# A change to a kernel

A Trainium2 kernel in raw Bass. Each change is traced through the code before it is run; then its result is given, and at the end why.

## The inputs

From the reference program:

~~~python
D_MODEL = 1024
BATCH = 1
SEQ = 512
DEPTH = 1
CHUNK = 64
Q_BLOCK = 128
PLE_DIM = 256
D_MIX = D_MODEL
D_ATTN = D_MIX // 2
D_CONV = D_MIX - D_ATTN
N_HEADS_A = 4
HEAD_DIM_V = D_ATTN // N_HEADS_A
HEAD_DIM_QK = HEAD_DIM_V // 2
CONV_WIDTH = 3
N_IN_PARTS = 8
D_IN = 4 * D_ATTN + 4 * D_CONV
EPS = 1e-6
SUBLN_EPS = 1e-5
N_META = 16
MLA_HEADS = 8
MLA_Q_RANK = 384
MLA_KV_RANK = 256
MLA_NOPE = 128
MLA_ROPE = 64
MLA_V = 128
ROPE_HALF = MLA_ROPE // 2
ROPE_THETA = 10000.0
GLA_HEADS = 4
GLA_DK = D_MODEL // 2
GLA_DV = D_MODEL
GLA_HK = GLA_DK // GLA_HEADS
GLA_HV = GLA_DV // GLA_HEADS
GLA_GATE_RANK = 16
GLA_TAU = 16.0
GLA_CHUNK = 16
PEER_HEADS = 8
PEER_NKEYS = 128
PEER_EXPERTS = PEER_NKEYS * PEER_NKEYS
PEER_QDIM = 256
PEER_HALF = PEER_QDIM // 2
PEER_TOPK = 16
PEER_BLOCK = 16
SPLITS = (MLA_Q_RANK, MLA_KV_RANK, MLA_ROPE, GLA_DK, GLA_DK, GLA_DV, GLA_GATE_RANK, GLA_DV, D_MODEL, D_MODEL)
_drawn_inputs = setup_inputs
def setup_inputs(seed=0):
    out = dict(first_inputs(seed))
    for name, value in second_inputs(seed + 1).items():
        if name != "x":
            out[name + "_2"] = value
    return out
def setup_inputs(seed=0):
    import zlib
    import numpy as np
    out = dict(_drawn_inputs(seed))
    spreads = {}
    factors = {'lambda_k1': 2.709,
     'lambda_q2': 2.903,
     'subln_gain': 3.712,
     'post_norm_gain': 2.822,
     'ple_norm_gain': 4.058,
     'norm_mix_2': 3.971,
     'mla_q_norm_2': 8.0,
     'mla_kv_norm_2': 8.0,
     'qn_nope_2': 8.0,
     'qn_pe_2': 8.0,
     'kn_nope_2': 8.0,
     'kn_pe_2': 8.0,
     'gla_b_a_2': 3.8,
     'gla_norm_2': 22.13,
     'norm_ffn_2': 25.768}
    for name, (base, spread) in spreads.items():
        noise = np.random.default_rng([zlib.crc32(name.encode()), seed]).standard_normal(out[name].shape)
        drawn = base * np.exp(spread * noise) if base else spread * noise
        out[name] = __import__('jax').numpy.asarray(drawn.astype(out[name].dtype))
    for name, factor in factors.items():
        out[name] = (out[name] * factor).astype(out[name].dtype)
    return out
~~~

## The kernel

This version passes the check below. Parts that the changes do not touch are left out, as marked.

~~~python
from contextlib import ExitStack
import numpy as np
import concourse.bass as bass
from concourse import mybir
F32 = mybir.dt.float32
BF16 = mybir.dt.bfloat16
F32R = mybir.dt.float32r
U32 = mybir.dt.uint32
ALU = mybir.AluOpType
ACT = mybir.ActivationFunctionType
AX_X = mybir.AxisListType.X
P = 128
D = 1024
KD = D // P
T = 512
TT = T // P
META = 16
TM = T + META
# ... lines 19 to 26 left out
ROPE = 64
SCALE_M = (128 + ROPE) ** -0.5
HG = 4
HK = 128
HV = 256
TAU = 16.0
LEVELS = [64, 32, 16, 8, 4, 2, 1]
HP = 8
# ... lines 35 to 56 left out
for _name, _n in (("pre", 8), ("mix", 8), ("subln", 1), ("conv", 12), ("post", 8), ("ple", 8), ("qnorm", 3),
                  ("kvnorm", 2), ("qn", 1), ("kn", 1), ("qp", 1), ("kp", 1), ("ba", 4), ("gnorm", 2),
                  ("ffn", 8), ("lam", 4), ("eps", 1), ("subeps", 1)):
    VEC[_name] = (_at, _n)
# ... lines 61 to 68 stand in the diff
           + [(f"gk{h}", 8, 128, True) for h in range(HG)] + [("ga0", 8, 16, True)]
# ... lines 70 to 77 stand in the diff
WN = {w[0]: n for n, w in enumerate(WEIGHTS)}
WAT = {}
# ... lines 80 to 89 left out
def psum_jobs():
    jobs = [("lam",), ("ss", "n1")]
# ... lines 92 to 120 left out
    for u in range(len(UNITS_M)):
        jobs.append(("MT", u))
        if u + 2 < len(UNITS_M):
            jobs.append(("MS", u + 2))
        if u in SIDE_M:
            jobs.append(SIDE_M[u])
# ... lines 127 to 142 stand in the diff
    jobs.append(("ss", "ffn"))
    jobs += [("pq", 0)]
    for h in range(HP):
        if h + 1 < HP:
            jobs.append(("pq", h + 1))
        jobs.append(("ps", h))
# ... lines 149 to 168 left out
def build(nc, A):
    ctx = ExitStack()
    with ctx:
        def sb(name, shape, dt=F32):
            return ctx.enter_context(nc.sbuf_tensor(name, shape, dt))
        def sem(name):
            return ctx.enter_context(nc.semaphore(name))
        def both(name, shape):
            with nc.sbuf_tensor(name, shape, F32) as wide:
                pass
            return wide, sb(name + "_parts", shape, F32R)
        wring, wparts = both("wring", [P, (NW + NU) * WSLOT])
        cst = sb("cst", [P, NCONST])
        vec = sb("vec", [P, NVEC])
        resid, h_upper = both("resid", [P, KD, TM])
        normed_x, h_lower = both("normed_x", [P, KD, TM])
        sqbuf = sb("sqbuf", [P, KD * TM])
# ... lines 186 to 192 stand in the diff
            return cst[:, at + a:at + (n if b is None else b)]
        def V(name, i=0):
            at, _ = VEC[name]
            return vec[:, at + i:at + i + 1]
        def view(start, *dims):
            n = int(np.prod(dims))
            assert start + n <= AREA, (start, dims)
            flat = area[:, start:start + n]
            if len(dims) == 1:
                return flat
# ... lines 203 to 208 stand in the diff
        sq_hi = sqbuf[:, 2112:4224]
        qT = view(0, 4, T)
        kT = view(2048, 4, T)
        v_tok = view(4096, TT, 512)
        zaT = view(6144, 4, T)
# ... lines 214 to 219 stand in the diff
        pin = view(20488, 2, T)
        cT = sqbuf[:, 2112:4160].rearrange("p (a b) -> p a b", a=4)
        mixedT = view(0, KD, T)
# ... lines 223 to 238 left out
        gv = view(4160, TT, 1024)
        gvm = view(8256, 1024)
        oT = view(9280, KD, T)
# ... lines 242 to 248 left out
        attT = sqbuf[:, 3680:3680 + T]
        state = view(19584, TT, HV)
# ... lines 251 to 257 stand in the diff
        sc = view(2048, HP, 2 * TT, P)
        at = 10240
# ... lines 260 to 302 left out
        weights_split = sem("weights_split")
        part_rounded = sem("part_rounded")
# ... lines 305 to 310 stand in the diff
        squares = sem("squares")
        rooted = sem("rooted")
# ... lines 313 to 315 left out
        lam_ready = sem("lam_ready")
# ... lines 317 to 324 stand in the diff
        mprobs = sem("mprobs")
# ... lines 326 to 332 left out
        kd_exp = sem("kd_exp")
# ... lines 334 to 341 stand in the diff
        hot = sem("hot")
# ... lines 343 to 367 left out
        def pair(key):
            n = JOB[key] % NPAIR
            return ps[:, 2 * n:2 * n + 2, :]
        def flat(key):
            return pair(key).rearrange("p a b -> p (a b)")
        def when_filled(eng, key):
            eng.wait_ge(filled[JOB[key] % NPAIR], JOB[key] // NPAIR + 1)
        def when_emptied(eng, key):
            eng.wait_ge(emptied[JOB[key] % NPAIR], JOB[key] // NPAIR + 1)
        def fills(ins, key):
            ins.then_inc(filled[JOB[key] % NPAIR], 1)
        def empties(ins, key):
            ins.then_inc(emptied[JOB[key] % NPAIR], 1)
# ... lines 381 to 394 left out
        def _(sp):
# ... lines 396 to 400 left out
            for g, (name, k, n, _) in enumerate(WEIGHTS):
                before = WEIGHTS[g - NW][0] if g >= NW else None
# ... lines 403 to 419 left out
                if before == "za1":
                    sp.dma_start(xs, A["xT"]).then_inc(x_in, 16)
                if before == "tb3":
                    sp.wait_ge(x2_stored, 64)
                    sp.dma_start(xs, A["x2"]).then_inc(x2_in, 16)
# ... lines 425 to 477 left out
        def _(pe):
            def claim(key):
                if JOB[key] >= NPAIR:
                    n = JOB[key] - NPAIR
                    pe.wait_ge(emptied[n % NPAIR], n // NPAIR + 1)
# ... lines 483 to 485 left out
            def project(key, name, tiles, src, k_tiles, width=T):
                claim(key)
                arrived(name)
                out = flat(key)
                w = W(name)
                for a, m in enumerate(tiles):
                    for at, n in ((0, T), (T, META)) if width == TM else ((0, T),):
                        for k in range(k_tiles):
                            mm = pe.matmul(out[:, a * 512 + at:a * 512 + at + n], w[:, k, m * P:(m + 1) * P],
                                           src[:, k, at:at + n], start=(k == 0), stop=(k == k_tiles - 1))
                fills(mm, key)
            def split_arrived(name):
                pe.wait_ge(weights_split, SPLIT.index(name) + 1)
                return W_parts(name)
            def three(out, a_parts, b_parts, first, last):
                (a_up, a_low), (b_up, b_low) = a_parts, b_parts
                pe.matmul(out, a_up, b_up, start=first, stop=False)
                pe.matmul(out, a_up, b_low, start=False, stop=False)
                return pe.matmul(out, a_low, b_up, start=False, stop=last)
            def h_parts(k, a, n):
                return h_upper[:, k, a:a + n], h_lower[:, k, a:a + n]
            def project_h(key, width=T, rows=P, ready=None):
                name = f"{key[0]}{key[1]}"
                claim(key)
                up, low = split_arrived(name)
                out = flat(key)
                tiles = max(1, WEIGHTS[WN[name]][2] // P)
                for m in range(tiles):
                    for at, n in ((0, T), (T, META)) if width == TM else ((0, T),):
                        for k in range(KD):
                            if ready is not None and m == 0 and at == 0:
                                pe.wait_ge(h_ready, ready + k + 1)
                            d = slice(m * P, m * P + rows)
# ... lines 519 to 524 stand in the diff
                up, low = split_arrived(name)
                for a, t in enumerate(tiles):
                    n = P if t < TT else META
                    for k in range(KD):
                        mm = three(flat(key)[0:n, a * 256:a * 256 + 256], h_parts(k, t * P, n),
                                   (up[:, k, :], low[:, k, :]), k == 0, k == KD - 1)
                fills(mm, key)
            def tokens(key, name, tiles, src, k_tiles, col0, width):
# ... lines 533 to 603 left out
            for u, (h, i) in enumerate(UNITS_A):
# ... lines 605 to 608 left out
                fills(mm, ("T", u))
                if u + 2 < len(UNITS_A):
                    scores_a(u + 2)
                if side:
                    g, m = side.pop(0)
                    project_h((g, m))
                if u:
                    outputs_a(u - 1)
# ... lines 617 to 634 stand in the diff
            project_h(("ckv", 0), TM)
            project_h(("ckv", 1), TM)
            project_h(("kpe", 0), TM)
# ... lines 638 to 640 left out
            claim(("rot", "kpe"))
# ... lines 642 to 711 left out
            for u, (h, i) in enumerate(UNITS_M):
# ... lines 713 to 717 left out
                fills(pe.transpose(flat(("MT", u))[0:META, 512:640], mp[:, u % 3, nk:nk + META], ident), ("MT", u))
                if u + 2 < len(UNITS_M):
                    scores_m(u + 2)
                if u in SIDE_M:
                    side_m(*SIDE_M[u])
# ... lines 723 to 733 stand in the diff
                    mm = pe.matmul(flat(("z", h))[:, a:a + n], wa2_sb[:, h * P:(h + 1) * P], gaT[0:16, a:a + n],
                                   start=True, stop=True)
                fills(mm, ("z", h))
            def level(h, n):
                key = ("lev", h, n)
                claim(key)
# ... lines 740 to 746 left out
            def gate_quarter(h, q):
# ... lines 748 to 751 left out
                up, low = split_arrived(f"ta{h}") if q == 0 else W_parts(f"ta{h}")
# ... lines 753 to 757 left out
            def output_quarter(h, q):
                key = ("oa", h)
                m = q // 2
                if q == 0:
                    claim(key)
                    arrived(f"oa{h}")
                for k in range(4 * (q % 2), 4 * (q % 2) + 4):
                    mm = pe.matmul(pair(key)[:, m, :], W(f"oa{h}")[:, k, m * P:(m + 1) * P], ya[:, k, :],
                                   start=(k == 0), stop=(k == KD - 1))
                if q == 3:
# ... lines 768 to 773 stand in the diff
                level(h, 1)
                gate_quarter(h, 1)
# ... lines 776 to 779 left out
                if h + 1 < HG:
# ... lines 781 to 806 left out
                claim(key)
# ... lines 808 to 810 left out
                for e in range(2):
                    for c in range(TT):
                        pe.matmul(pair(key)[:, e, c * P:(c + 1) * P], gv[:, c, h * HV + e * P:h * HV + (e + 1) * P],
                                  attT[:, c * P:(c + 1) * P], start=True, stop=False)
# ... lines 815 to 831 stand in the diff
                project(("pq", h), f"pq{h}", (0, 1), hs, KD)
            query(0)
            for h in range(HP):
                if h + 1 < HP:
                    query(h + 1)
                key = ("ps", h)
                claim(key)
                when_emptied(pe, ("pq", h))
# ... lines 840 to 916 left out
        def _(act):
# ... lines 918 to 922 left out
            def copy_out(key, dst, src, func=ACT.Copy, scale=1.0):
                when_filled(act, key)
                empties(act.activation(dst, src, func, scale=scale), key)
            def square(name, dst, src):
# ... lines 927 to 930 left out
                act.activation(dst, src, ACT.Square).then_inc(squared, 1)
            def root(name, width, eps="eps"):
                k = NORM[name]
                if k >= 2:
                    act.wait_ge(normed, k - 1)
                when_filled(act, ("ss", name))
                r = rt[:, k % 2, 0:width]
                empties(act.activation(r, flat(("ss", name))[:, 0:width], ACT.Ln, bias=V(eps),
                                       scale=1.0 / NORMS[k][1]), ("ss", name))
                when_emptied(act, ("ss", name))
                act.activation(r, r, ACT.Exp, scale=-0.5).then_inc(rooted, 1)
            def square_two(name, m, src, width=T):
# ... lines 943 to 946 left out
                act.activation(dst, src, ACT.Square).then_inc(squares, 1)
# ... lines 948 to 953 left out
            def round_h(turn, name, width):
                for k in range(KD):
                    if k < KD - 1:
                        act.wait_ge(norm_part, (KD - 1) * turn + k + 1)
                    else:
                        act.wait_ge(normed, NORM[name] + 1)
                    act.activation(h_upper[:, k, 0:width], normed_x[:, k, 0:width], ACT.Copy).then_inc(h_rounded_k, 1)
# ... lines 961 to 965 left out
            for m in range(2):
                copy_out(("v", m), v_tok[:, :, 256 * m:256 * m + 256],
                         flat(("v", m)).rearrange("p (t n) -> p t n", t=TT))
            def exps_a(u):
# ... lines 970 to 973 left out
                for m in range(2):
# ... lines 975 to 980 stand in the diff
            side = [(g, m) for g in ("c", "u", "zc", "b", "za") for m in (0, 1)]
            exps_a(0)
            exps_a(1)
            for u, (h, i) in enumerate(UNITS_A):
# ... lines 985 to 987 left out
                copy_out(("T", u), pT_sb[:, u % 2, 0:nk], flat(("T", u))[:, 0:nk])
                if side:
# ... lines 990 to 994 left out
                    if g == "za":
                        copy_out((g, m), zaT[:, 2 * m:2 * m + 2, :], pair((g, m)), ACT.Silu)
# ... lines 997 to 1001 left out
            when_emptied(act, ("O", len(UNITS_A) - 1))
# ... lines 1003 to 1010 stand in the diff
                copy_out(("wo", m), mixedT[:, 2 * m:2 * m + 2, :], pair(("wo", m)))
            root("post", T)
            for m in range(4):
# ... lines 1014 to 1019 stand in the diff
            for m in range(4):
                act.wait_ge(x2_ready, m + 1)
                square_two("mix", m, resid[:, 2 * m:2 * m + 2, :], TM)
            root("mix", TM)
# ... lines 1024 to 1073 left out
            for u, (h, i) in enumerate(UNITS_M):
# ... lines 1075 to 1081 left out
                if u in SIDE_M:
                    g, m = key = SIDE_M[u]
                    if g == "gq":
                        copy_out(key, gq[:, 2 * m:2 * m + 2, :], pair(key), scale=HK ** -0.5)
                    elif g == "gk":
                        copy_out(key, gk[:, m, :], flat(key)[:, 0:TM])
                    else:
                        copy_out(key, gaT[0:16, :], flat(key)[0:16, 0:TM])
                if u:
                    copy_m(u - 1)
# ... lines 1092 to 1101 stand in the diff
                when_filled(act, key)
                if h:
# ... lines 1104 to 1107 left out
                empties(act.activation(b, flat(key)[:, 0:TM], ACT.Abs, bias=V("ba", h)), key)
                when_emptied(act, key)
# ... lines 1110 to 1115 stand in the diff
                if h:
                    when_filled(act, ("go", h - 1))
# ... lines 1118 to 1120 left out
                for n, s in enumerate(LEVELS):
# ... lines 1122 to 1127 left out
                    if n == 3:
# ... lines 1129 to 1131 left out
                        empties(act.activation(gate_a[:, h % 2, :, :], pair(("ta", h)), ACT.Sigmoid), ("ta", h))
# ... lines 1133 to 1137 left out
                    when_filled(act, ("st", h - 1, TT - 1))
                act.activation(kdt[0:META, TT, :], flat(key)[0:META, 512:640], ACT.Copy)
# ... lines 1140 to 1161 stand in the diff
            root("ffn", T)
            act.wait_ge(normed, NORM["ffn"] + 1)
            act.activation(h_hl[0], hs, ACT.Copy).then_inc(h_rounded, 1)
            def query(h):
                if h >= 2:
                    when_filled(act, ("ps", h - 2))
                copy_out(("pq", h), pq[:, 2 * (h % 2):2 * (h % 2) + 2, :], pair(("pq", h)))
# ... lines 1169 to 1173 left out
            def round_early(g):
                act.wait_ge(u_in, 16 * g + 16)
                when_filled(act, ("pre", g - 2, 1) if g >= 2 else ("pq", HP - 1))
                act.activation(early_u_hl[g % 2][0], u_raw, ACT.Copy).then_inc(u_rounded, 1)
# ... lines 1178 to 1189 left out
            def copy_tokens(n, i):
                dst = stage[:, n % 2, :].rearrange("p (j t) -> p t j", t=HALF)
                for q in range(4):
                    act.wait_ge(spread, 4 * (4 * n + i) + q + 1)
                    act.activation(dst[:, bass.ds(16 * i + 4 * q, 4), :],
                                   ps[:, q, :].rearrange("p (t j) -> p t j", t=4), ACT.Copy).then_inc(copied, 1)
            def round_u(g, s):
                act.wait_ge(u_in, 16 * g + 16)
                at_least(act, pre_done, EG * (g - EARLY) - EG)
                act.activation(u_hl[s][0], u_raw, ACT.Copy).then_inc(u_rounded, 1)
            def round_v(g, s):
                act.wait_ge(v_in, 16 * g + 16)
                at_least(act, out_done, KD * g - KD)
                act.activation(v_hl[s][0], v_raw, ACT.Copy).then_inc(v_rounded, 1)
# ... lines 1204 to 1211 left out
            def round_coef(g, s, j, src):
                act.wait_ge(coef_mult, EG * g + j + 1)
                act.activation(c_hl[s][0][:, j, :], src[:, j, :], ACT.Copy).then_inc(coef_rounded, 1)
# ... lines 1215 to 1248 left out
        def _(dve):
# ... lines 1250 to 1257 left out
            def scale_by(dst, src, gain, r, last=None):
                ins = dve.scalar_tensor_tensor(dst, src, gain, r, ALU.mult, ALU.mult)
# ... lines 1260 to 1267 left out
            dve.tensor_tensor(small[:, 0:2], vec[:, VEC["lam"][0]:VEC["lam"][0] + 2],
                              vec[:, VEC["lam"][0] + 2:VEC["lam"][0] + 4], ALU.mult).then_inc(lam_ready, 1)
# ... lines 1270 to 1275 left out
            def split_norm(turn, name, gain, width):
                r = inverse(name, width)
                def lower(k):
                    dve.wait_ge(h_rounded_k, KD * turn + k + 1)
                    dve.tensor_tensor(h_lower[:, k, 0:width], normed_x[:, k, 0:width], h_upper[:, k, 0:width],
                                      ALU.subtract).then_inc(h_ready, 1)
                for k in range(KD):
                    ins = dve.scalar_tensor_tensor(normed_x[:, k, 0:width], resid[:, k, 0:width], V(gain, k), r,
# ... lines 1284 to 1289 left out
            def stats_a(u):
# ... lines 1291 to 1295 left out
                for m in range(2):
                    ins = dve.scalar_tensor_tensor(probs[:, u % 3, m, 0:nk], C("dist", T - nk, T), -SLOPES[h] / SCALE_A,
# ... lines 1298 to 1301 left out
                dve.tensor_scalar(st[:, 2:4], st[:, 0:2], -SCALE_A, None, ALU.mult).then_inc(stats_ready, 1)
            def combine_a(u):
# ... lines 1304 to 1309 left out
                link(dve.reciprocal(st[:, 6:8], st[:, 4:6]))
                link(dve.tensor_scalar(weights_p[:, u % 2, 0:nk], probs[:, u % 3, 1, 0:nk], st[:, 7:8], small[:, 4:5],
# ... lines 1312 to 1317 stand in the diff
                    link(dve.tensor_scalar(dst, gT[:, a, 0:T], V("conv", a), None, ALU.mult))
                    link(dve.scalar_tensor_tensor(dst, gT[:, a, 1:T + 1], V("conv", 4 + a), dst, ALU.mult, ALU.add))
                    link(dve.scalar_tensor_tensor(dst, gT[:, a, 2:T + 2], V("conv", 8 + a), dst, ALU.mult, ALU.add))
            side = [(g, m) for g in ("c", "u", "zc", "b", "za") for m in (0, 1)]
# ... lines 1322 to 1325 left out
            for u in range(len(UNITS_A)):
# ... lines 1327 to 1330 left out
                if side:
                    g, m = side.pop(0)
                    if g == "u":
                        when_filled(dve, (g, m))
                        when_emptied(dve, ("c", m))
                        empties(dve.tensor_tensor(gT[:, 2 * m:2 * m + 2, 2:T + 2], cT[:, 2 * m:2 * m + 2, :],
                                                  pair((g, m)), ALU.mult), (g, m))
# ... lines 1338 to 1340 left out
                    if g == "b":
                        when_filled(dve, (g, m))
                        when_emptied(dve, ("zc", m))
                        sz = szT[:, 2 * m:2 * m + 2, :]
# ... lines 1345 to 1351 stand in the diff
                scale_by(mx, mx, V("subln"), r, True)
# ... lines 1353 to 1364 stand in the diff
                link(dve.tensor_tensor(sg, sg, eT[:, 2 * m:2 * m + 2, :], ALU.mult))
                when_filled(dve, ("pg", 3))
                x = resid[:, 2 * m:2 * m + 2, 0:T]
                dve.tensor_tensor(x, x, sg, ALU.add).then_inc(x2_ready, 1)
# ... lines 1369 to 1377 left out
            def rope(n, key, dst, turned, cos, sin, tmp):
# ... lines 1379 to 1384 left out
                dve.tensor_tensor(dst, dst, tmp, ALU.add).then_inc(roped, 1)
# ... lines 1386 to 1394 left out
            def copy_part(name):
                dst, src, _ = part(name)
# ... lines 1397 to 1412 left out
            def stats_m(u):
# ... lines 1414 to 1420 left out
                dve.tensor_scalar(st[:, 1:2], st[:, 0:1], -SCALE_M, None, ALU.mult).then_inc(neg_max, 1)
            stats_m(0)
            stats_m(1)
            def probs_m(u):
# ... lines 1425 to 1428 left out
                dve.tensor_scalar(mp[:, u % 3, 0:n], mp[:, u % 3, 0:n], st[:, 3:4], None, ALU.mult).then_inc(mprobs, 1)
# ... lines 1430 to 1435 left out
            def level_difference(h, n):
# ... lines 1437 to 1439 left out
                dve.tensor_tensor(wl[n % 2].rearrange("p (b x) -> p b x", x=2 * s), b, mid,
                                  ALU.subtract).then_inc(level_diff, 1)
# ... lines 1442 to 1444 left out
            def choose(h, n):
                key = ("lev", h, n)
                when_filled(dve, key)
                src = flat(key)[:, 0:T].rearrange("p (c t) -> p c t", c=TT)
# ... lines 1449 to 1456 left out
            def cumulate(h):
# ... lines 1458 to 1460 left out
                dve.tensor_tensor_scan(b, C("reset"), la, 0.0, ALU.mult, ALU.add).then_inc(cumulated, 1)
            cumulate(0)
            for h in range(HG):
# ... lines 1464 to 1470 left out
                dve.tensor_tensor(qb, qb, gq[:, h, :], ALU.mult).then_inc(qb_ready, 1)
                for n in range(1, 8):
# ... lines 1473 to 1478 left out
                    dve.tensor_tensor(kl[n % 2][:, 0:T], gk[:, h, 0:T], wl[n % 2], ALU.mult).then_inc(level_qk, 1)
# ... lines 1480 to 1491 left out
                dve.tensor_tensor(kl[0][:, T:TM], b[:, TM - 1:TM].to_broadcast([P, META]), b[:, T:TM],
                                  ALU.subtract).then_inc(kd_diff, 1)
                choose(h, 7)
                dve.wait_ge(kd_exp, h + 1)
                dve.tensor_tensor(kl[0], kl[0], gk[:, h, :], ALU.mult).then_inc(kd_ready, 1)
# ... lines 1497 to 1503 left out
                for c in range(TT):
                    key = ("st", h, c)
                    when_filled(dve, key)
                    src = flat(key)[:, 0:HV]
                    if c == 0:
                        empties(dve.tensor_copy(state[:, 0, :], src), key)
                    else:
                        when_emptied(dve, ("st", h, c - 1))
                        empties(dve.scalar_tensor_tensor(state[:, c, :], state[:, c - 1, :], dec[:, c - 1:c], src,
                                                         ALU.mult, ALU.add), key)
            for h in range(HG):
                r = inverse(f"g{h}", T)
                for e in range(2):
                    scale_by(oT[:, 2 * h + e, :], oT[:, 2 * h + e, :], V("gnorm", e), r, e == 1)
            dve.wait_ge(normed, NORM[f"g{HG - 1}"] + 1)
# ... lines 1519 to 1534 stand in the diff
                x = resid[:, 2 * m:2 * m + 2, 0:T]
                empties(dve.tensor_tensor(x, x, pair(("w2", m)), ALU.add), ("w2", m))
            when_emptied(dve, ("w2", 3))
            big_norm("ffn", "ffn", normed_x, resid)
            dve.wait_ge(h_rounded, 1)
            dve.tensor_tensor(h_hl[1], hs, h_hl[0], ALU.subtract).then_inc(h_split, 1)
# ... lines 1541 to 1554 left out
            for h in range(HP):
# ... lines 1556 to 1558 left out
                for lo, hi, at, n in ((0, 4, 0, TOPK), (4, TOPK, CA, 4)):
                    ins = dve.tensor_tensor(cand[:, :, at:at + (hi - lo) * n].rearrange("p t (a b) -> p t a b", b=n),
# ... lines 1561 to 1565 left out
                ins = dve.tensor_tensor(ent[:, :, 2, heads], best, best[:, :, 0:1].to_broadcast([P, TT, TOPK]),
# ... lines 1567 to 1596 left out
            for t in range(TT):
                e3 = ent[:, t, 2, :].rearrange("p (h k) -> p h k", h=HP)
                ins = dve.tensor_tensor(e3, e3, bsum[:, t, :].unsqueeze(2).to_broadcast([P, HP, TOPK]), ALU.mult)
# ... lines 1600 to 1609 left out
            def split_u(g, s):
                dve.wait_ge(u_rounded, g + 1)
                dve.tensor_tensor(u_hl[s][1], u_raw, u_hl[s][0], ALU.subtract).then_inc(u_split, 1)
            def split_v(g, s):
                dve.wait_ge(v_rounded, g + 1)
                dve.tensor_tensor(v_hl[s][1], v_raw, v_hl[s][0], ALU.subtract).then_inc(v_split, 1)
# ... lines 1616 to 1618 left out
            def coefs(g, s, turn, src=None):
                dve.wait_ge(g_in[s], 16 * turn)
                src = coef if src is None else src
                def multiply(j):
# ... lines 1623 to 1625 left out
                    dve.tensor_tensor(c, c, gslot[s][:, :, j, :], ALU.mult).then_inc(coef_mult, 1)
                def split(j):
                    dve.wait_ge(coef_rounded, EG * g + j + 1)
                    dve.tensor_tensor(c_hl[s][1][:, j, :], src[:, j, :], c_hl[s][0][:, j, :],
                                      ALU.subtract).then_inc(coef_done, 1)
# ... lines 1631 to 1635 left out
            def add(g):
                at_least(dve, added, KD * g)
                for m in range(KD):
                    dve.wait_ge(out_done, KD * g + m + 1)
                    x = resid[:, m, 0:T]
                    dve.tensor_tensor(x, x, ps[:, 4 + m % 4, :], ALU.add).then_inc(added, 1)
# ... lines 1642 to 1661 left out
        def _(pool):
            pool.wait_ge(first_consts, 32)
            for i, name in enumerate(SPLIT):
# ... lines 1665 to 1669 left out
                up, low = W_parts(name)
                nc.gpsimd.tensor_tensor(up, W(name), C("ones", 0, 1).unsqueeze(1).to_broadcast([P, k, n]),
                                        ALU.mult).then_inc(part_rounded, 1)
                pool.wait_ge(part_rounded, i + 1)
                nc.gpsimd.tensor_tensor(low, W(name), up, ALU.subtract).then_inc(weights_split, 1)
            def weigh(step):
                for q in range(4):
                    pool.wait_ge(hot_n1, 4 * step + q + 1)
                    one = oneA[:, 4 * q:4 * q + 4, :]
                    nc.gpsimd.tensor_tensor(one, one, entT[:, 2, bass.ds(16 * step + 4 * q, 4)].unsqueeze(2)
                                            .to_broadcast([P, 4, P]), ALU.mult).then_inc(hot, 1)
            for g in range(EARLY + 1):
                pool.wait_ge(u_rounded, g + 1)
                nc.gpsimd.tensor_tensor(early_u_hl[g % 2][1], u_raw, early_u_hl[g % 2][0],
                                        ALU.subtract).then_inc(u_split, 1)
# ... lines 1685 to 1691 left out
def tables():
# ... lines 1693 to 1701 left out
    for m in range(P):
        low = m % ROPE < ROPE // 2
# ... lines 1704 to 1725 left out
def kernel(**inputs):
# ... lines 1727 to 1730 left out
    def cols(a):
# ... lines 1732 to 1756 left out
    w1, w2 = x["w_in"][0], x["w_in_2"][0]
    part = {}
    def cut(name, m, width=256):
# ... lines 1760 to 1807 left out
~~~

## The check

Each version is built for the chip and then run in the instruction-level simulator with its race detector on. The run must end, and the outputs must be finite and agree with the reference within bounds. A version can fail by a data race, a semaphore race, a deadlock, NaN or inf, wrong values, a read of memory that it has not written, or a refusal by the build. The simulator fills memory that was never written with NaN and refuses most reads of bytes that still belong to an earlier tile.

## Change 1, to the kernel above

~~~diff
--- before.py
+++ after.py
@@ -61,8 +61,8 @@
     _at += _n
 NVEC = _at
 WEIGHTS = ([(f"{g}{m}", 8, 256, True) for g in ("q", "k", "v", "c", "u", "zc", "b", "za") for m in (0, 1)]
-           + [(f"wo{m}", 8, 256, False) for m in range(4)] + [("ple", 2, 1024, False)]
-           + [(f"pg{m}", 8, 256, False) for m in range(4)]
+           + [(f"wo{m}", 8, 256, True) for m in range(4)] + [("ple", 2, 1024, False)]
+           + [(f"pg{m}", 8, 256, True) for m in range(4)]
            + [("cq0", 8, 256, True), ("cq1", 8, 128, True), ("ckv0", 8, 128, True), ("ckv1", 8, 128, True),
               ("kpe0", 8, 128, True), ("uqn0", 3, 512, False), ("uqn1", 3, 512, False), ("uqp", 3, 512, False),
               ("ukv0", 2, 1024, False), ("ukv1", 2, 1024, False), ("gq0", 8, 256, True), ("gq1", 8, 256, True)]
@@ -70,8 +70,8 @@
            + [(f"gv{g}", 8, 256, True) for g in range(4)]
            + [(f"{g}{m}", 8, 256, g == "ta") for m in range(4) for g in ("ta", "oa")]
            + [(f"gg{m}", 8, 256, True) for m in range(4)]
-           + [(f"{g}{m}", 8, 256, g == "tb") for m in range(4) for g in ("tb", "ob")]
-           + [(f"w2{m}", 8, 256, False) for m in range(4)] + [(f"pq{m}", 8, 256, False) for m in range(HP)])
+           + [(f"{g}{m}", 8, 256, True) for m in range(4) for g in ("tb", "ob")]
+           + [(f"w2{m}", 8, 256, True) for m in range(4)] + [(f"pq{m}", 8, 256, False) for m in range(HP)])
 WSLOT = 2048
 NW = 4
 NU = 2
@@ -127,16 +127,17 @@
         if u:
             jobs.append(("MO", u - 1))
     jobs.append(("MO", len(UNITS_M) - 1))
+    jobs.append(("z", 0))
     jobs += [("gv", g, m) for g in range(4) for m in (0, 1)]
-    jobs.append(("z", 0))
     for h in range(HG):
         jobs += [("lev", h, 0), ("ta", h)] + [("lev", h, n) for n in (1, 2, 3)]
         if h + 1 < HG:
             jobs.append(("z", h + 1))
         jobs += [("lev", h, 4), ("lev", h, 5), ("oa", h), ("lev", h, 6), ("lev", h, 7), ("kd", h)]
         jobs += [("st", h, c) for c in range(TT)] + [("go", h)]
+    jobs.append(("gg", 0))
     jobs += [("ss", f"g{h}") for h in range(HG)]
-    jobs += [("gg", h) for h in range(HG)]
+    jobs += [("gg", h) for h in range(1, HG)]
     for m in range(4):
         jobs += [("tb", m), ("ob", m)]
     jobs += [("w2", m) for m in range(4)]
@@ -186,7 +187,7 @@
         rt = sb("rt", [P, 2, 1056])
         small = sb("small", [P, 320])
         AREA = 25600
-        area = sb("area", [P, AREA])
+        area, area_parts = both("area", [P, AREA])
         ps = ctx.enter_context(nc.psum_tensor("ps", [P, 8, 512], F32))
         def C(name, a=0, b=None):
             at, n = CONST[name]
@@ -203,6 +204,8 @@
             if len(dims) == 2:
                 return flat.rearrange("p (a b) -> p a b", a=dims[0])
             return flat.rearrange("p (a b c) -> p a b c", a=dims[0], b=dims[1])
+        def blocks(start, width=T):
+            return area_parts[:, start:start + KD * width].rearrange("p (k t) -> p k t", k=KD)
         xs = resid[:, :, 0:T]
         hs = normed_x[:, :, 0:T]
         small_sq = [sqbuf[:, 0:1056], sqbuf[:, 1056:2112]]
@@ -214,6 +217,10 @@
         gT = view(8192, 4, T + 2)
         szT = view(10248, 4, T)
         mixin = view(12296, KD, T)
+        MIXIN_PARTS = (h_lower[:, :, 0:T], blocks(12296))
+        X1_PARTS = (h_lower[:, :, 0:T], blocks(12296))
+        O_PARTS = (blocks(16384), blocks(9280))
+        MIX_PARTS = (blocks(20480), blocks(0))
         probs = view(21512, 6, 512).rearrange("p (s m) k -> p s m k", s=3)
         weights_p = view(18440, 2, 512)
         pT_sb = view(19464, 2, 512)
@@ -251,7 +258,7 @@
         kdt = view(20608, TT + 1, P)
         qb = view(14976, T)
         mixT = view(0, KD, T)
-        mix_tmp = view(24016, 2, T)
+        mix_tmp = view(24576, 2, T)
         gate_a = rt[:, :, 0:1024].rearrange("p s (a b) -> p s a b", a=2)
         gate_s = sq_hi[:, 0:2048].rearrange("p (s a b) -> p s a b", s=2, a=2)
         pq = view(0, 4, T)
@@ -305,6 +312,9 @@
         norm_part = sem("norm_part")
         h_rounded_k = sem("h_rounded_k")
         h_ready = sem("h_ready")
+        pair_made = sem("pair_made")
+        pair_rounded = sem("pair_rounded")
+        pair_split = sem("pair_split")
         x2_stored = sem("x2_stored")
         x2_in = sem("x2_in")
         squared = sem("squared")
@@ -317,8 +327,6 @@
         stats_ready = sem("stats_ready")
         exp_done = sem("exp_done")
         probs_ready = sem("probs_ready")
-        mixin_ready = sem("mixin_ready")
-        x1_ready = sem("x1_ready")
         x2_ready = sem("x2_ready")
         roped = sem("roped")
         neg_max = sem("neg_max")
@@ -334,8 +342,6 @@
         kd_ready = sem("kd_ready")
         decays = sem("decays")
         qb_ready = sem("qb_ready")
-        mixed = sem("mixed")
-        gated = sem("gated")
         soft_diff = sem("soft_diff")
         soft_exp = sem("soft_exp")
         entries = sem("entries")
@@ -519,6 +525,17 @@
                             mm = three(out[0:rows, m * 512 + at:m * 512 + at + n], (up[:, k, d], low[:, k, d]),
                                        h_parts(k, at, n), k == 0, k == KD - 1)
                 fills(mm, key)
+            def project_parts(key, parts, turn, order=range(KD)):
+                claim(key)
+                up, low = split_arrived(f"{key[0]}{key[1]}")
+                for m in range(2):
+                    d = slice(m * P, (m + 1) * P)
+                    for n, k in enumerate(order):
+                        if key[1] == 0 and m == 0 and n % 2 == 0:
+                            pe.wait_ge(pair_split, 4 * turn + n // 2 + 1)
+                        mm = three(pair(key)[:, m, :], (up[:, k, d], low[:, k, d]),
+                                   (parts[0][:, k, :], parts[1][:, k, :]), n == 0, n == KD - 1)
+                fills(mm, key)
             def tokens_h(key, tiles):
                 name = f"{key[0]}{key[1]}"
                 claim(key)
@@ -617,18 +634,16 @@
             outputs_a(len(UNITS_A) - 1)
             for n in range(2):
                 sums(f"sl{n}", ones, [[0], [T]])
-            pe.wait_ge(mixin_ready, 2)
             for m in range(4):
-                project(("wo", m), f"wo{m}", (0, 1), mixin, KD)
+                project_parts(("wo", m), MIXIN_PARTS, 0, (4, 5, 6, 7, 0, 1, 2, 3))
             pe.wait_ge(p_in, 16)
             for m in range(4):
                 project(("ple", m), "ple", (2 * m, 2 * m + 1), pin, 2)
                 if m == 0:
                     big_sums("post")
             big_sums("ple")
-            pe.wait_ge(x1_ready, 1)
             for m in range(4):
-                project(("pg", m), f"pg{m}", (0, 1), xs, KD)
+                project_parts(("pg", m), X1_PARTS, 1)
             big_sums("mix", TM)
             project_h(("cq", 0), ready=KD)
             project_h(("cq", 1))
@@ -723,11 +738,7 @@
                 if u:
                     outputs_m(u - 1)
             outputs_m(len(UNITS_M) - 1)
-            for g in range(4):
-                tokens_h(("gv", g, 0), range(TT))
-                tokens_h(("gv", g, 1), (TT,))
             pe.wait_ge(keys_in, 32)
-            when_emptied(pe, ("gv", 3, 1))
             def decay_input(h):
                 claim(("z", h))
                 for a, n in ((0, T), (T, META)):
@@ -768,6 +779,10 @@
                     fills(mm, key)
             when_emptied(pe, ("ga", 0))
             decay_input(0)
+            for g in range(4):
+                tokens_h(("gv", g, 0), range(TT))
+                tokens_h(("gv", g, 1), (TT,))
+            when_emptied(pe, ("gv", 3, 1))
             for h in range(HG):
                 level(h, 0)
                 gate_quarter(h, 0)
@@ -815,17 +830,16 @@
                         mm = pe.matmul(pair(key)[:, e, c * P:(c + 1) * P], state[:, c, e * P:(e + 1) * P],
                                        qb[:, c * P:(c + 1) * P], start=False, stop=True)
                 fills(mm, key)
+            project_h(("gg", 0))
             for h in range(HG):
                 sums(f"g{h}", ones, [[0, T]])
-            for h in range(HG):
+            for h in range(1, HG):
                 project_h(("gg", h))
             for m in range(4):
                 project_h(("tb", m))
-                pe.wait_ge(gated, HG)
-                project(("ob", m), f"ob{m}", (0, 1), oT, KD)
-            pe.wait_ge(mixed, 4)
+                project_parts(("ob", m), O_PARTS, 2)
             for m in range(4):
-                project(("w2", m), f"w2{m}", (0, 1), mixT, KD)
+                project_parts(("w2", m), MIX_PARTS, 3)
             big_sums("ffn")
             pe.wait_ge(normed, NORM["ffn"] + 1)
             def query(h):
@@ -975,6 +989,9 @@
                     e = act.activation(probs[:, u % 3, m, 0:nk], probs[:, u % 3, m, 0:nk], ACT.Exp,
                                        bias=st[:, 2 + m:3 + m], scale=SCALE_A, accum_out=st[:, 4 + m:5 + m])
                 e.then_inc(exp_done, 1)
+            def round_pair(n, parts, k, src):
+                act.wait_ge(pair_made, n + 1)
+                act.activation(parts[0][:, k:k + 2, :], src[:, k:k + 2, :], ACT.Copy).then_inc(pair_rounded, 1)
             def copy_a(u):
                 h, i = UNITS_A[u]
                 copy_out(("O", u), mixin[:, h, i * P:(i + 1) * P], flat(("O", u))[:, 0:P])
@@ -1003,8 +1020,13 @@
             for n in range(2):
                 square(f"sl{n}", small_sq[NORM[f"sl{n}"] % 2][:, 0:1024].rearrange("p (a b) -> p a b", a=2),
                        mixin[:, 2 * n:2 * n + 2, :])
+            when_filled(act, ("za", 1))
+            round_pair(0, MIXIN_PARTS, 4, mixin)
+            round_pair(1, MIXIN_PARTS, 6, mixin)
             for n in range(2):
                 root(f"sl{n}", 1024, "subeps")
+            round_pair(2, MIXIN_PARTS, 0, mixin)
+            round_pair(3, MIXIN_PARTS, 2, mixin)
             for m in range(4):
                 when_filled(act, ("wo", m))
                 square_two("post", m, pair(("wo", m)))
@@ -1014,6 +1036,8 @@
                 when_filled(act, ("ple", m))
                 square_two("ple", m, pair(("ple", m)))
                 copy_out(("ple", m), eT[:, 2 * m:2 * m + 2, :], pair(("ple", m)))
+            for m in range(4):
+                round_pair(4 + m, X1_PARTS, 2 * m, xs)
             root("ple", T)
             for m in range(4):
                 copy_out(("pg", m), sgT[:, 2 * m:2 * m + 2, :], pair(("pg", m)), ACT.Sigmoid)
@@ -1092,10 +1116,6 @@
                 if u + 2 < len(UNITS_M):
                     exps_m(u + 2)
             copy_m(len(UNITS_M) - 1)
-            for g in range(4):
-                cols = slice(256 * g, 256 * g + 256)
-                copy_out(("gv", g, 0), gv[:, :, cols], flat(("gv", g, 0)).rearrange("p (t n) -> p t n", t=TT))
-                copy_out(("gv", g, 1), gvm[0:META, cols], flat(("gv", g, 1))[0:META, 0:256])
             def decay_terms(h):
                 key = ("z", h)
                 b = bc[h % 2]
@@ -1110,6 +1130,10 @@
                 link(act.activation(b, b, ACT.Exp, scale=-1.0))
                 act.activation(b, b, ACT.Ln, bias=C("ones", 0, 1)).then_inc(zbias, 1)
             decay_terms(0)
+            for g in range(4):
+                cols = slice(256 * g, 256 * g + 256)
+                copy_out(("gv", g, 0), gv[:, :, cols], flat(("gv", g, 0)).rearrange("p (t n) -> p t n", t=TT))
+                copy_out(("gv", g, 1), gvm[0:META, cols], flat(("gv", g, 1))[0:META, 0:256])
             for h in range(HG):
                 b = bc[h % 2]
                 act.wait_ge(cumulated, h + 1)
@@ -1140,22 +1164,35 @@
                 empties(act.activation(kdt[:, 0:TT, :].rearrange("p a b -> p (a b)"), flat(key)[:, 0:T], ACT.Copy), key)
                 copy_out(("go", h), oT[:, 2 * h:2 * h + 2, :], pair(("go", h)))
             when_emptied(act, ("go", HG - 1))
-            for h in range(HG):
+            def square_head(h):
                 square(f"g{h}", norm_sq(f"g{h}")[:, 0:1024].rearrange("p (a b) -> p a b", a=2),
                        oT[:, 2 * h:2 * h + 2, :])
-                if h >= 1:
-                    root(f"g{h - 1}", T)
-            root(f"g{HG - 1}", T)
-            def gate(key, func, k, before):
-                when_filled(act, key)
-                if before is not None:
-                    before()
-                empties(act.activation(gate_s[:, k % 2, :, :], pair(key), func), key)
+            square_head(0)
+            square_head(1)
+            def silu(h):
+                if h >= 2:
+                    act.wait_ge(pair_made, 8 + h - 1)
+                copy_out(("gg", h), gate_s[:, h % 2, :, :], pair(("gg", h)), ACT.Silu)
+            def sigmoid(m):
+                if m < 2:
+                    act.wait_ge(pair_made, 8 + HG)
+                else:
+                    when_emptied(act, ("ob", m - 2))
+                copy_out(("tb", m), gate_s[:, m % 2, :, :], pair(("tb", m)), ACT.Sigmoid)
+            silu(0)
             for h in range(HG):
-                gate(("gg", h), ACT.Silu, h, (lambda: act.wait_ge(gated, h - 1)) if h >= 2 else None)
+                root(f"g{h}", T)
+                if h + 2 < HG:
+                    square_head(h + 2)
+            for h in range(HG):
+                if h + 1 < HG:
+                    silu(h + 1)
+                round_pair(8 + h, O_PARTS, 2 * h, oT)
+            sigmoid(0)
             for m in range(4):
-                gate(("tb", m), ACT.Sigmoid, m,
-                     (lambda: act.wait_ge(gated, HG)) if m < 2 else (lambda: when_emptied(act, ("ob", m - 2))))
+                if m + 1 < 4:
+                    sigmoid(m + 1)
+                round_pair(12 + m, MIX_PARTS, 2 * m, mixT)
             for m in range(4):
                 when_emptied(act, ("w2", m))
                 square_two("ffn", m, xs[:, 2 * m:2 * m + 2, :])
@@ -1312,6 +1349,10 @@
                                        ALU.mult, ALU.mult))
                 dve.scalar_tensor_tensor(weights_p[:, u % 2, 0:nk], probs[:, u % 3, 0, 0:nk], st[:, 6:7],
                                          weights_p[:, u % 2, 0:nk], ALU.mult, ALU.add).then_inc(probs_ready, 1)
+            def split_pair(n, parts, k, src):
+                dve.wait_ge(pair_rounded, n + 1)
+                dve.tensor_tensor(parts[1][:, k:k + 2, :], src[:, k:k + 2, :], parts[0][:, k:k + 2, :],
+                                  ALU.subtract).then_inc(pair_split, 1)
             def conv_part(m):
                 for a in (2 * m, 2 * m + 1):
                     dst = mixin[:, 4 + a, :]
@@ -1345,7 +1386,9 @@
                         empties(dve.tensor_tensor(sz, sz, pair((g, m)), ALU.mult), (g, m))
                         when_emptied(dve, (g, m))
                         mx = mixin[:, 4 + 2 * m:6 + 2 * m, :]
-                        dve.tensor_tensor(mx, mx, sz, ALU.mult)
+                        dve.tensor_tensor(mx, mx, sz, ALU.mult).then_inc(pair_made, 1)
+            for n in range(2):
+                split_pair(n, MIXIN_PARTS, 4 + 2 * n, mixin)
             for n in range(2):
                 r = inverse(f"sl{n}", 1024).rearrange("p (a b) -> p a b", a=2)
                 mx = mixin[:, 2 * n:2 * n + 2, :]
@@ -1353,12 +1396,19 @@
                 dve.wait_ge(normed, NORM[f"sl{n}"] + 1)
                 when_emptied(dve, ("za", n))
                 dve.scalar_tensor_tensor(mx, mx, 1.0 - LAMBDA_INIT, zaT[:, 2 * n:2 * n + 2, :],
-                                         ALU.mult, ALU.mult).then_inc(mixin_ready, 1)
+                                         ALU.mult, ALU.mult).then_inc(pair_made, 1)
+            for n in range(2):
+                split_pair(2 + n, MIXIN_PARTS, 2 * n, mixin)
             big_norm("post", "post", mixedT, mixedT)
             dve.wait_ge(x_in, 16)
-            dve.tensor_tensor(xs, xs, mixedT, ALU.add).then_inc(x1_ready, 1)
+            for m in range(4):
+                x = xs[:, 2 * m:2 * m + 2, :]
+                dve.tensor_tensor(x, x, mixedT[:, 2 * m:2 * m + 2, :], ALU.add).then_inc(pair_made, 1)
+                if m:
+                    split_pair(3 + m, X1_PARTS, 2 * m - 2, xs)
+            split_pair(7, X1_PARTS, 6, xs)
             big_norm("ple", "ple", eT, eT)
-            dve.wait_ge(x1_ready, 1)
+            dve.wait_ge(pair_made, 8)
             for m in range(4):
                 when_emptied(dve, ("pg", m))
                 sg = sgT[:, 2 * m:2 * m + 2, :]
@@ -1519,16 +1569,20 @@
             for h in range(HG):
                 when_emptied(dve, ("gg", h))
                 o = oT[:, 2 * h:2 * h + 2, :]
-                dve.tensor_tensor(o, o, gate_s[:, h % 2, :, :], ALU.mult).then_inc(gated, 1)
+                dve.tensor_tensor(o, o, gate_s[:, h % 2, :, :], ALU.mult).then_inc(pair_made, 1)
+                if h:
+                    split_pair(7 + h, O_PARTS, 2 * h - 2, oT)
+            split_pair(11, O_PARTS, 6, oT)
             for m in range(4):
                 when_filled(dve, ("ob", m))
                 when_emptied(dve, ("tb", m))
                 if m:
-                    dve.wait_ge(mixed, m)
+                    dve.wait_ge(pair_made, 12 + m)
                 empties(dve.tensor_tensor(mix_tmp, gate_s[:, m % 2, :, :], pair(("ob", m)), ALU.mult), ("ob", m))
                 when_emptied(dve, ("ob", m))
                 x = mixT[:, 2 * m:2 * m + 2, :]
-                dve.tensor_tensor(x, x, mix_tmp, ALU.add).then_inc(mixed, 1)
+                dve.tensor_tensor(x, x, mix_tmp, ALU.add).then_inc(pair_made, 1)
+                split_pair(12 + m, MIX_PARTS, 2 * m, mixT)
             dve.wait_ge(x2_in, 16)
             for m in range(4):
                 when_filled(dve, ("w2", m))
~~~

### Trace

1. Hunks in order.
   - WEIGHTS: the split flag becomes True for wo, pg, ob, w2.
   - Jobs: ("z",0) goes before the gv jobs, ("gg",0) before the ss g jobs.
   - `area` gains the F32R alias `area_parts`; `blocks` and four part pairs are added.
   - `mix_tmp` moves from 24016 to 24576.
   - Semaphores: pair_made, pair_rounded, pair_split come in; mixin_ready, x1_ready, mixed, gated go.
   - PE: `project_parts` replaces `project` for wo, pg, ob, w2; z0 precedes gv; gg0 precedes the g sums.
   - ACT: `round_pair` is added, decay_terms(0) precedes the gv copies, and the GLA tail is rebuilt with silu and sigmoid.
   - DVE: `split_pair` is added, with increments at each product or sum.

2. Does each wait count the right event? pair_made rises on DVE only: the two b products give 1, 2; the sl results 3, 4; the x1 pairs 5 to 8; the gated oT pairs 9 to 12; the mixT pairs 13 to 16. `round_pair(n)` waits n+1, with n = 0..3, 4..7, 8..11, 12..15 issued in that order. `split_pair(n)` waits pair_rounded n+1 in the same order. PE waits `4 * turn + n // 2 + 1`: turn 0 gives 1 to 4 in order 4,5,6,7,0..3, matching pairs starting at 4, 6, 0, 2. Turn 3 ends at 16, and the last split is n=15. Each semaphore has one incrementing engine, so no other engine can meet a wait early.

3. MIXIN memory. The rounded part goes into h_lower, which aliases normed_x and is read by the first projections. Can ACT overwrite it early? `when_filled(act, ("za", 1))` precedes round 0, and za1 is the last of those projections. The Trainium skill's TensorE page says matmuls complete in program order, so all earlier reads have ended. The low part is `blocks(12296)`, identical to mixin. `split_pair` subtracts in place at equal addresses, after ACT's read, through pair_rounded. The squares of mixin 0..3 are earlier on ACT, and their sums feed the roots sl0 and sl1 that precede pair_made 3 and 4.

4. Deadlock at wo? DVE blocks on splits 0 and 1 before the sl normalisation. ACT does rounds 0 and 1 before root sl0, and they need only pair_made 1 and 2. PE issues the sl sums before wo0. wo0 then waits for splits 3 and 4, which follow the roots. No cycle appears.

5. X1. Rounds 4 to 7 rewrite h_lower after ACT waited for all four wo jobs, so its readers are done. DVE's low part at 12296..16391 follows those rounds. On DVE: m=0 makes 5, m=1 makes 6 then split 4, m=3 makes 8 then split 6, then split 7. ACT comes here after the ple copies and before `root("ple")`; DVE needs that root only after split 7. Later `x + sg` on xs waits for pg emptied, hence for the pg matmuls that waited on every split. The next split_norm write of normed_x follows x2, so pg has finished reading. The places of eT and sgT are left out.

6. z0 before gv. The PE order matches the job order, so the claims still rotate correctly. ACT handles decay_terms(0), then gv. Could z0's buffer meet MLA data? z0 is filled after outputs_m of the last unit, and ACT runs the last copy_m first. The `bc` buffers coexist with gv throughout the head loop, so overlapping the gv copies with cumulate(0) adds no pair of users that later heads lack. `when_emptied(pe, ("gv", 3, 1))` still stands before the head loop.

7. gg0 and the sums, with NPAIR read as 4 from the eight banks in pairs. The jobs run gg0, g0, g1, g2, g3, gg1. g3 reuses gg0's pair, and silu(0) empties it before any root. g2 needs square_head(2), which follows root g0. gg1 reuses g0's pair, emptied by root g0. No cycle.

8. Does silu(0) damage live squares? gate_s slot 0 is sqbuf 2112..3135. It is now written before the g sums finish, where the earlier code wrote it after all roots. The squares go to `norm_sq(...)`, whose definition is left out. small_sq at 0..2111 would be disjoint; a slot in sq_hi would not. The printed lines show no overlap. attT at 3680 was last read in ("go",3), which ACT waited for.

9. Gate chain. silu(2) waits pair_made 9 and silu(3) waits 10: the products that consumed slots 0 and 1. ACT issues silu(1), round 8, silu(2), round 9, silu(3), round 10, round 11. DVE makes 9, makes 10, split 8, makes 11, split 9, makes 12, split 10, split 11. Every wait has its source earlier. sigmoid(0) and (1) wait 12, so both slots are free. sigmoid(2) waits ob0 emptied, after DVE read slot 0.

10. tb and ob. PE runs tb0, ob0 (splits 9 to 12), tb1. ACT runs sigmoid 0, sigmoid 1, round 12. DVE's split 12 waits for round 12, which needs tb1 filled; tb1's claim goes back to gg2, already emptied. tb3 needs tb1 emptied by sigmoid(1). ob2's claim needs ob0 emptied, before split 12. At m=3, ACT only performs round 15, so nothing waits forward. The `wait_ge(pair_made, 12 + m)` guards mix_tmp exactly as the old `mixed` count did.

11. Space of the late parts. O upper is 16384..20479, overlapping state from 19584; its last PE read is ("go",3), complete before any gating. O low is 9280..13375 = oT. MIX upper is 20480..24575, overlapping the dead kdt; mix_tmp at 24576..25599 ends exactly at AREA. MIX low is 0..4095 = mixT. All four are disjoint while ob and w2 run. The u_raw address and its DMA waits are left out. pq later reuses 0..2047 after its job is filled, behind w2.

12. Weights. wo, pg, ob, w2 are 8 by 256 = 2048 words, one slot each, like existing split weights, so the ring does not grow. Pool splits SBUF to SBUF, which is legal. PE uses them in WEIGHTS order, including tb before ob. The slot release waits are left out. Turning these to three-product form changes rounding only: up·up, up·low, low·up with one start and one stop. ACT writes and DVE subtracts into F32R, forms already used for h. Semaphores net minus one.

13. Forecast: no fault follows from the printed lines. The riskiest new access is the early silu(0) write to gate_s beside the pending g squares, whose buffer is not shown; next is the in-place low part over oT, closed by pair_rounded and pair_split. A race at the former is the leading alternative; a pass is expected.

Verdict before the run: it passes the check (chance of passing: 75 in 100).

### Result

The version passed the check.

## Why change 1 passed

A near version deadlocked:

~~~text
DeadlockException: Deadlock detected!
simulate(): machine quiescent with 16 timeline(s) still parked — deadlock:
  core 0 I-10250: parked on SemWait { wait: SyncWait { sync_type: semaphore, id: 133, ant_name: Some("rooted"), wait_mode: sem_ge_imm, wait_value: Some(27), wait_reg: None }, receive_overhead_ns: 7 }
  core 0 I-11862: parked on SemWait { wait: SyncWait { sync_type: semaphore, id: 116, ant_name: Some("filled3"), wait_mode: sem_ge_imm, wait_value: Some(78), wait_reg: None }, receive_overhead_ns: 35 }
[cut]
~~~

From that version to this one:

~~~diff
--- before.py
+++ after.py
@@ -1165,10 +1165,9 @@
                 copy_out(("go", h), oT[:, 2 * h:2 * h + 2, :], pair(("go", h)))
             when_emptied(act, ("go", HG - 1))
-            for h in range(HG):
+            def square_head(h):
                 square(f"g{h}", norm_sq(f"g{h}")[:, 0:1024].rearrange("p (a b) -> p a b", a=2),
                        oT[:, 2 * h:2 * h + 2, :])
-                if h >= 1:
-                    root(f"g{h - 1}", T)
-            root(f"g{HG - 1}", T)
+            square_head(0)
+            square_head(1)
             def silu(h):
                 if h >= 2:
@@ -1182,4 +1181,8 @@
                 copy_out(("tb", m), gate_s[:, m % 2, :, :], pair(("tb", m)), ACT.Sigmoid)
             silu(0)
+            for h in range(HG):
+                root(f"g{h}", T)
+                if h + 2 < HG:
+                    square_head(h + 2)
             for h in range(HG):
                 if h + 1 < HG:
~~~

The change puts `jobs.append(("gg", 0))` before the four g sums, so the pairs (n modulo NPAIR, four as read here) run gg0, g0, g1, g2, and g3 lands on gg0's pair again. On PE, `claim` makes sum g3 wait until gg0 is emptied. Only `silu(0)` empties gg0.

In the passing version `silu(0)` stands before the loop of `root(f"g{h}", T)`. It needs only gg0 filled, which PE issues before the sums. Then root g0 lets `square_head(2)` run, root g1 lets `square_head(3)` run, and g3 can be claimed.

The near version ran all four roots first and `silu(0)` after them. ACT in root g3 waits for g3 to be filled, PE waits for gg0 to be emptied, and the emptying instruction is queued behind that root. That is a cycle.

The message fits: a wait on "rooted" for 27 is likely DVE in `inverse` for g3. The norm numbers are left out, so the name is not confirmed. The deciding rule comes from the code: `claim` waits for the pair's previous job to be emptied, and each engine here issues its list in order.

The trace in hindsight. The forecast was right. Step 7 decided it: g3 takes gg0's pair and `silu(0)` empties it before any root, the very order the near version lacked. Two slips of numbering: step 4 says wo0 "waits for splits 3 and 4"; in that step's own numbering (splits 0 and 1 first) these are splits 2 and 3, and wo0 waits for pair_split 1 to 4. Step 10 mixes the numberings too: its "ob0 (splits 9 to 12)" are pair_split counts, which are splits 8 to 11, while its "split 12" is the call `split_pair(12, ...)` that runs only after ob0 is filled. Steps 5, 8, 11 and 12 rested partly on left-out lines: the places of eT and sgT, `norm_sq`, u_raw, the weight slot waits. Step 7 read NPAIR as 4, and "filled3" agrees. The pass settles, for the simulator only, the step 8 doubt about the early gate_s write; a chip run is not run.

To carry over. When a job is moved ahead of others in a rotating PSUM order, find the later job that gets its buffer and check that the engine which empties the first does so before it waits for the second.
